# A change to a kernel

A Trainium2 kernel in raw Bass. Each change is traced through the code before it is run; then its result is given, and at the end why.

## The inputs

From the reference program:

~~~python
D_MODEL = 1024
BATCH = 1
SEQ = 512
DEPTH = 1
CHUNK = 64
Q_BLOCK = 128
EPS = 1e-6
D_FF = 2816
N_MOD = 9
CONV_WIDTH = 512
CONV_GROUPS = 8
CONV_K = 3
MLA_HEADS = 4
QK_NOPE = 128
QK_ROPE = 64
V_HEAD = 128
Q_LORA = 384
KV_LORA = 256
ROPE_THETA = 10000.0
MLA_WIDTH = MLA_HEADS * V_HEAD
MIX_WIDTH = CONV_WIDTH + MLA_WIDTH
IN_COLS = 3 * CONV_WIDTH + Q_LORA + KV_LORA + QK_ROPE
kernel_name = "hymba_conv_mla_macaron_adaln_block"
_drawn_inputs = setup_inputs
def setup_inputs(seed: int = 0) -> dict:
    key = jax.random.key(seed)
    ks = iter(jax.random.split(key, 32))
    f32 = jnp.float32
    L = DEPTH
    def nrm(shape, fan_in, scale=1.0):
        return jax.random.normal(next(ks), shape, f32) * (scale * fan_in ** -0.5)
    def gain(shape):
        return 1.0 + 0.05 * jax.random.normal(next(ks), shape, f32)
    x = jax.random.normal(next(ks), (BATCH, SEQ, D_MODEL), f32)
    c = jax.random.normal(next(ks), (BATCH, D_MODEL), f32)
    offset = jax.random.randint(next(ks), (BATCH, 1), 0, 4096)
    positions = (offset + jnp.arange(SEQ)[None, :]).astype(jnp.int32)
    return {
        "x": x,
        "c": c,
        "positions": positions,
        "ada_w": nrm((L, D_MODEL, N_MOD * D_MODEL), D_MODEL, 0.5),
        "ada_b": 0.02 * jax.random.normal(next(ks), (L, N_MOD * D_MODEL), f32),
        "norm_ffn1_g": gain((L, D_MODEL)),
        "ffn1_w1": nrm((L, D_MODEL, D_FF), D_MODEL),
        "ffn1_w3": nrm((L, D_MODEL, D_FF), D_MODEL),
        "ffn1_w2": nrm((L, D_FF, D_MODEL), D_FF),
        "norm_mix_g": gain((L, D_MODEL)),
        "w_in": nrm((L, D_MODEL, IN_COLS), D_MODEL),
        "conv_w": nrm((L, CONV_K, CONV_WIDTH), CONV_K),
        "q_norm_g": gain((L, Q_LORA)),
        "w_uq": nrm((L, Q_LORA, MLA_HEADS * (QK_NOPE + QK_ROPE)), Q_LORA),
        "kv_norm_g": gain((L, KV_LORA)),
        "w_ukv": nrm((L, KV_LORA, MLA_HEADS * (QK_NOPE + V_HEAD)), KV_LORA),
        "out_norm_g": gain((L, MIX_WIDTH)),
        "w_out": nrm((L, MIX_WIDTH, D_MODEL), MIX_WIDTH),
        "norm_ffn2_g": gain((L, D_MODEL)),
        "ffn2_w1": nrm((L, D_MODEL, D_FF), D_MODEL),
        "ffn2_w3": nrm((L, D_MODEL, D_FF), D_MODEL),
        "ffn2_w2": nrm((L, D_FF, D_MODEL), D_FF),
        "final_norm_g": gain((D_MODEL,)),
    }
def setup_inputs(seed=0):
    import zlib
    import numpy as np
    out = dict(_drawn_inputs(seed))
    spreads = {}
    factors = {'norm_ffn1_g': 6.601,
     'norm_mix_g': 2.961,
     'q_norm_g': 8.0,
     'kv_norm_g': 5.431,
     'out_norm_g': 15.742,
     'norm_ffn2_g': 8.0}
    for name, (base, spread) in spreads.items():
        noise = np.random.default_rng([zlib.crc32(name.encode()), seed]).standard_normal(out[name].shape)
        drawn = base * np.exp(spread * noise) if base else spread * noise
        out[name] = __import__('jax').numpy.asarray(drawn.astype(out[name].dtype))
    for name, factor in factors.items():
        out[name] = (out[name] * factor).astype(out[name].dtype)
    return out
~~~

## The kernel

This version passes the check below. Parts that the changes do not touch are left out, as marked.

~~~python
from contextlib import ExitStack
import math
import concourse.bass as bass
from concourse import mybir
F32 = mybir.dt.float32
F32R = mybir.dt.float32r
I32 = mybir.dt.int32
ALU = mybir.AluOpType
ACT = mybir.ActivationFunctionType
AX_X = mybir.AxisListType.X
P = 128
D_MODEL, SEQ, D_FF, N_MOD = 1024, 512, 2816, 9
CONV_WIDTH, CONV_K, HEADS = 512, 3, 4
QK_NOPE, QK_ROPE, V_HEAD, Q_LORA, KV_LORA = 128, 64, 128, 384, 256
CHUNK, EPS, ROPE_THETA = 64, 1e-6, 10000.0
DT = D_MODEL // P
TT = SEQ // P
FT = D_FF // P
CT = CONV_WIDTH // P
QT, KT = Q_LORA // P, KV_LORA // P
UW = 1024
# ... lines 22 to 26 left out
QH = QK_NOPE + QK_ROPE
KVH = QK_NOPE + V_HEAD
SCALE = float(QH) ** -0.5
U_A1 = 0
U_B1 = U_A1 + 2 * FT
U_Z = U_B1 + 3 * DT
# ... lines 33 to 38 left out
N_FFN1, N_MIX, N_KV, N_Q, N_HEAD, N_FFN2, N_FINAL = 0, 1, 2, 3, 4, 8, 9
SQ_BASE = {N_FFN1: 0, N_MIX: 8, N_KV: 16, N_Q: 18, N_FFN2: 21, N_FINAL: 29}
ADD_BASE = {N_FFN1: 0, N_MIX: 8, N_KV: 15, N_Q: 17, N_FFN2: 20, N_FINAL: 27}
SQ_TURN = {N_MIX: 0, N_KV: 1, N_Q: 2, N_FFN2: 3, N_FINAL: 4}
AP_BASE = {N_FFN1: 0, N_MIX: 8, N_KV: 16, N_Q: 18, N_HEAD: 25, N_FFN2: 29, N_FINAL: 37}
# ... lines 44 to 47 left out
K_COLS = 420
K_ALL = K_COLS + 3 * P
SQUARE = 32
QUARTERS = P // SQUARE
# ... lines 52 to 60 left out
HALF_COLS = D_MODEL // 2
# ... lines 62 to 64 left out
ADA_START = 11
LAG = 3
WARM_START, WARM_SQUARES, WARM_ROOT, WARM_NORMED, WARM_HEADS = 5, 11, 4, 14, 9
FREE = 1
def hybrid_block(nc, x, c, positions, ada_w, ada_b, norm_ffn1_g, ffn1_w1, ffn1_w3, ffn1_w2, norm_mix_g,
                 w_in, conv_w, q_norm_g, w_uq, kv_norm_g, w_ukv, out_norm_g, w_out, norm_ffn2_g,
                 ffn2_w1, ffn2_w3, ffn2_w2, final_norm_g, consts, out):
    with ExitStack() as ctx:
        def sem(name):
            return ctx.enter_context(nc.semaphore(name))
# ... lines 75 to 92 left out
        xres = at("xres", [P, DT, SEQ])
        hh_at = top[0]
        hh = at("hh", [P, DT, SEQ], F32R)
        hl_at = top[0]
        hl = at("hl", [P, DT, SEQ], F32R)
        raw = [at(f"raw{b}", [P, UW]) for b in range(2)]
        wh = [at(f"wh{b}", [P, UW], F32R) for b in range(2)]
        wl = [at(f"wl{b}", [P, UW], F32R) for b in range(2)]
        kst = at("kst", [P, K_COLS + 2])
        vcol = at("vcol", [P, V_COLS + 10])
        mods = at("mods", [P, N_MOD * DT])
# ... lines 104 to 106 left out
        a_cols = at("a_cols", [P, 3, DT])
# ... lines 108 to 114 left out
        bias_col = at("bias_col", [P, 32])
# ... lines 116 to 128 left out
        sq = at("sq", [P, 2, SEQ])
        sacc = at("sacc", [P, SEQ])
        turned = at("turned", [P, D_MODEL])
        region = -(-(top[0] - 128) // 256) * 256 + 128
        (gh, gl, ada_ring, acc), end = place(region, ("gh", [P, FT, SEQ], F32R), ("gl", [P, FT, SEQ], F32R),
                                             ("ada_ring", [P, 4, D_MODEL], F32), ("acc", [P, D_MODEL], F32))
# ... lines 135 to 143 left out
        (zkv, zq, ckh, ckl, cqh, cql), e3 = place(
            region, ("zkv", [P, KT, SEQ], F32), ("zq", [P, QT, SEQ], F32),
            ("ckh", [P, KT, SEQ], F32R), ("ckl", [P, KT, SEQ], F32R),
            ("cqh", [P, QT, SEQ], F32R), ("cql", [P, QT, SEQ], F32R))
# ... lines 148 to 162 left out
        pb = [ctx.enter_context(nc.psum_tensor(f"pb{i}", [P, SEQ], F32)) for i in range(8)]
        norm_bank = pb[7]
        ident = kst[:, K_IDENT:K_IDENT + P]
        one_col = kst[:, K_ONE:K_ONE + 1]
# ... lines 167 to 171 left out
        start_mods, tokens_squared = sem("start_mods"), sem("tokens_squared")
        vec1_landed, vec2_landed = sem("vec1_landed"), sem("vec2_landed")
        vecc_landed, vecc_turned, c_ready, start_step = sem("vecc_landed"), sem("vecc_turned"), sem("c_ready"), sem("start_step")
        bias_done, bias_ready, s_first = sem("bias_done"), sem("bias_ready"), sem("s_first")
        first_landed = [sem("first_landed0"), sem("first_landed1")]
        ada_landed = [sem(f"ada_landed{i}") for i in range(4)]
        raw_landed = [sem("raw_landed0"), sem("raw_landed1")]
        kn_landed = [sem("kn_landed0"), sem("kn_landed1")]
        hi_ready, lo_ready, unit_done = sem("hi_ready"), sem("lo_ready"), sem("unit_done")
        vec_turned, vec_ready, sigc_ready, siluc_ready = sem("vec_turned"), sem("vec_ready"), sem("sigc_ready"), sem("siluc_ready")
        cs_step, cs_ready = sem("cs_step"), sem("cs_ready")
        x_turned, x_copied = sem("x_turned"), sem("x_copied")
        ada_turned, ada_folded, ada_summed = sem("ada_turned"), sem("ada_folded"), sem("ada_summed")
        ada_direct = sem("ada_direct")
        ada_step, mods_ready, cols_ready = sem("ada_step"), sem("mods_ready"), sem("cols_ready")
        sq_ready, sq_added, sacc_clear = sem("sq_ready"), sem("sq_added"), sem("sacc_clear")
        col_done, rms_ready, rrms_ready, bc_done = sem("col_done"), sem("rms_ready"), sem("rrms_ready"), sem("bc_done")
        csq_ready, group_summed, group_rms_ready, group_r_ready = (
            sem("csq_ready"), sem("group_summed"), sem("group_rms_ready"), sem("group_r_ready"))
# ... lines 191 to 196 stand in the diff
        vh_ready, vl_ready = sem("vh_ready"), sem("vl_ready")
        q_done, ph_ready, pl_ready, q_roped = sem("q_done"), sem("ph_ready"), sem("pl_ready"), sem("q_roped")
        s_done, max_ready, nmax_ready = sem("s_done"), sem("max_ready"), sem("nmax_ready")
        exp_ready, eps_ready, ms_ready = sem("exp_ready"), sem("eps_ready"), sem("ms_ready")
        t_done, pth_ready, ptl_ready = sem("t_done"), sem("pth_ready"), sem("ptl_ready")
        pv_done, o_copied, gsq_ready = sem("pv_done"), sem("o_copied"), sem("gsq_ready")
        xg_ready, xg_turned, out_stored = sem("xg_ready"), sem("xg_turned"), sem("out_stored")
        o_scaled = [sem("even_o_scaled"), sem("odd_o_scaled")]
# ... lines 205 to 214 left out
        def cols(t, k, n=P):
            return t[:, k * n:(k + 1) * n]
# ... lines 217 to 222 left out
        HALF = DT // 2
# ... lines 224 to 231 left out
        def _(sp):
# ... lines 233 to 236 left out
            def start_load(g):
                v, half = divmod(g, 2)
                col = (D_MODEL if v == 0 else 0) + half * HALF_COLS
# ... lines 240 to 242 left out
            def load(n, par, src, width=UW):
                sp.wait_ge(lo_ready, n - 1)
                shape = list(src.shape)[1:]
                dst = raw[par][:, 0:width]
                if len(shape) == 2:
                    dst = dst.rearrange("p (k f) -> p k f", k=shape[0])
                sp.dma_start(dst, src).then_inc(raw_landed[par], 16)
            def up_units(base, f, i):
                col = sp.snap(i * P)
                load(base + 2 * i, 0, w1v[f][:, :, bass.ds(col, P)])
                load(base + 2 * i + 1, 1, w3v[f][:, :, bass.ds(col, P)])
            def down_units(base, f):
                with sp.Fori(0, DT // 2) as m:
                    for s in range(6):
                        p, kk = divmod(s, 3)
                        k0, n = B_FROM[kk], B_SPLIT[kk]
                        col = sp.snap(m * (2 * P) + p * P)
# ... lines 260 to 276 left out
            with sp.Fori(1, CT // 2 + 1) as m:
                for s in range(6):
                    p, which = divmod(s, 3)
# ... lines 280 to 338 left out
        def _(act):
            def split_hi(n, par, landed):
                act.wait_ge(raw_landed[par], landed)
                if not isinstance(n, int) or n >= 2:
                    act.wait_ge(unit_done, n - 1)
                act.activation(wh[par][:, :], raw[par][:, :], ACT.Copy).then_inc(hi_ready, 1)
            def landed(n):
                return 16 * (n // 2 + 1)
            def square(n, j, slot, src):
                if n != N_FFN1 or j >= 2:
                    act.wait_ge(sq_added, ADD_BASE[n] + j - 1)
                act.activation(sq[:, slot, :], src, ACT.Square).then_inc(sq_ready, 1)
            def root(n, width):
                act.wait_ge(col_done, n + 1)
                act.activation(rms[:, :], norm_bank[:, 0:TT], ACT.Sqrt, scale=1.0 / width,
                               bias=kst[:, K_COLS:K_COLS + 1]).then_inc(rms_ready, 1)
# ... lines 355 to 359 left out
            def norm_hi(idx, dst, shift=None):
                act.wait_ge(u_ready, idx + 1)
                if shift is None:
                    act.activation(dst, ubuf[:, idx % 3, :], ACT.Copy).then_inc(hh_ready, 1)
                else:
                    act.activation(dst, ubuf[:, idx % 3, :], ACT.Identity, bias=shift).then_inc(hh_ready, 1)
            def norm_model(n, shift_mod):
                for k in range(DT):
                    s = shift_mod * DT + k
                    norm_hi(AP_BASE[n] + k, hh[:, k, :], mods[:, s:s + 1])
            def up(base, f, first=0):
                with act.Fori(first, FT) as i:
                    act.activation(vcol[:, V_COLS + 9:V_COLS + 10], kst[:, K_COLS:K_COLS + 1], ACT.Sigmoid)
                    split_hi(base + 2 * i + 2, 0, 16 * i + landed(base + 2))
                    act.wait_ge(unit_done, base + 2 * i + 1)
                    act.wait_ge(s_ready, FREE + f * FT + i)
                    act.activation(sigb[:, :], pb[0][:, :], ACT.Sigmoid).then_inc(sig_ready, 1)
# ... lines 377 to 390 stand in the diff
                    act.wait_ge(tokens_squared, t)
                act.activation(turned[:, :], x_nat[:, t, :], ACT.Square, accum_out=ssq[:, t:t + 1]).then_inc(tokens_squared, 1)
            act.wait_ge(c_ready, 1)
            act.activation(sig_c[:, :], c_col[:, :], ACT.Sigmoid).then_inc(sigc_ready, 1)
            act.wait_ge(vec_ready, 1)
            sqrt_table(6)
            for t in range(TT):
                token_squares(t)
            act.wait_ge(tokens_squared, TT)
            act.activation(rms[:, :], ssq[:, :], ACT.Sqrt, scale=1.0 / D_MODEL, bias=kst[:, K_COLS:K_COLS + 1]).then_inc(rms_ready, 1)
            def copy_x(k):
                act.wait_ge(x_turned, k + 1)
                act.activation(xres[:, k, :], pb[X_BANK[k]][:, :], ACT.Copy).then_inc(x_copied, 1)
            def row_copy(g):
# ... lines 405 to 407 left out
                act.activation(ada_rows[0:1, :], pb[ROW_BANK[g]][0:1, :], ACT.Copy).then_inc(row_copied, 1)
# ... lines 409 to 429 left out
            act.activation(exact[:, :, :], kst2[:, :, :], ACT.Copy).then_inc(exact_ready, 1)
            act.activation(vcol[:, V_COLS + 9:V_COLS + 10], kst[:, K_COLS:K_COLS + 1], ACT.Sigmoid)
            act.wait_ge(unit_done, U_A1 + 3)
            act.activation(sigb[:, :], pb[0][:, :], ACT.Sigmoid).then_inc(sig_ready, 1)
            split_hi(U_A1 + 4, 0, landed(U_A1 + 4))
            act.wait_ge(bias_ready, 1)
            act.wait_ge(s_ready, FREE + 2)
            act.activation(sigb[:, :], pb[PLAIN_BANK[0]][:, :], ACT.Sigmoid, bias=bias_col[:, 0:1]).then_inc(sig_ready, 1)
            split_hi(U_A1 + 5, 1, landed(U_A1 + 5))
            act.wait_ge(g_ready, FREE + 1)
            act.activation(gh[:, 1, :], gbuf[:, :], ACT.Copy).then_inc(gh_ready, 1)
            act.wait_ge(g_ready, FREE + 2)
            act.activation(gh[:, 0, :], gbuf[:, :], ACT.Copy).then_inc(gh_ready, 1)
            up(U_A1, 0, 2)
            act.wait_ge(cs_step, 10)
            act.activation(cs[:, :], cs[:, :], ACT.Sin).then_inc(cs_ready, 1)
# ... lines 446 to 455 stand in the diff
                    dst = wh[1].rearrange("p (k f) -> p k f", k=DT)
                    act.activation(dst[:, :, 0:64], src, ACT.Copy)
                    act.activation(dst[:, :, 64:96], src[:, :, 32:64], ACT.Copy)
# ... lines 459 to 477 stand in the diff
            with act.Fori(0, CT // 2) as m:
                for s in range(6):
                    p, which = divmod(s, 3)
                    if which == 0:
                        act.wait_ge(unit_done, U_CONV + 6 * m + s + 1)
                        act.wait_ge(u_conv, FREE + 2 * m + p)
                        act.activation(cbuf[:, :], pb[CONV_BANKS[p][0]][:, :], ACT.Copy).then_inc(c_copied, 1)
                    split_hi(U_CONV + 6 * m + s + 2, s % 2, 48 * m + landed(U_CONV + s + 2))
            def conv_square(j):
                act.wait_ge(yc_ready, FREE + j + 1)
                act.wait_ge(sq_added, ADD_BASE[N_Q] + QT)
                if j >= 2:
                    act.wait_ge(group_summed, j - 1)
                act.activation(sq[:, j % 2, :], yc[:, j, :], ACT.Square).then_inc(csq_ready, 1)
            conv_square(0)
            conv_square(1)
            for t in range(QT):
                norm_hi(AP_BASE[N_Q] + t, cqh[:, t, :])
# ... lines 496 to 499 left out
            def head_hi(h):
# ... lines 501 to 505 left out
                src = raw[b][:, 0:QT * QH].rearrange("p (k f) -> p k f", k=QT)
# ... lines 507 to 525 left out
            def exp(h, q):
# ... lines 527 to 530 left out
                act.activation(probs[:, h % 2, P_OFF[i]:P_OFF[i + 1]], pb[3 + q % 2][:, 0:P * (i + 1)], ACT.Exp,
                               scale=SCALE, bias=nmax_s[:, e:e + 1], accum_out=rsum[:, TT * h + i:TT * h + i + 1]).then_inc(exp_ready, 1)
# ... lines 533 to 564 left out
            def conv_root():
                act.wait_ge(group_summed, CT)
                act.activation(group_rms.rearrange("p j t g -> p (j t g)"), pb[4][:, 0:2 * CT * TT], ACT.Sqrt, scale=1.0 / (CONV_WIDTH // 8),
                               bias=kst[:, K_COLS:K_COLS + 1]).then_inc(group_rms_ready, 1)
# ... lines 569 to 622 left out
            with act.Fori(0, DT // 2 - 1) as m:
                for s in range(6):
                    p, kk = divmod(s, 3)
# ... lines 626 to 629 left out
                    if kk == 2:
                        act.activation(xg[:, bass.ds(2 * m + p, 1), :], xres[:, bass.ds(2 * m + p, 1), :], ACT.Copy,
                                       scale=vcol[:, bass.ds(2 * m + p + V_GFIN, 1)]).then_inc(xg_ready, 1)
            for s in range(6):
                p, kk = divmod(s, 3)
# ... lines 635 to 644 left out
            for g in range(1, DT, 2):
                half, t = divmod(g, TT)
                act.wait_ge(xg_turned, g + 1)
                act.activation(o_nat[:, t, half * SEQ:(half + 1) * SEQ], pb[OUT_BANK[g]][:, :], ACT.Copy,
                               scale=rrms[:, t:t + 1]).then_inc(o_scaled[1], 1)
        @block.tensor
        def _(pe):
            def three(o, pairs, start, stop, check=False):
                last = None
                for j, (sh, sl, mh, ml) in enumerate(pairs):
                    for t, (a, b) in enumerate(((sh, mh), (sh, ml), (sl, mh))):
                        last = pe.matmul(o, a, b, start=start and j == 0 and t == 0,
                                         stop=stop and j == len(pairs) - 1 and t == 2)
                return last
            def unit(n):
                pe.wait_ge(lo_ready, n + 1)
# ... lines 661 to 665 left out
            def norm_sum(n, src, applied):
                if n >= 1:
                    pe.wait_ge(u_ready, applied)
                for t in range(TT):
                    last = pe.matmul(norm_bank[:, t:t + 1], src[:, t * P:(t + 1) * P], one_col, start=True, stop=True)
                last.then_inc(col_done, 1)
            def norm_sum_last(n, slot, applied):
                pe.wait_ge(u_ready, applied)
                pe.wait_ge(sq_added, ADD_BASE[n] + DT - 1)
                for t in range(TT):
                    pe.matmul(norm_bank[:, t:t + 1], cols(sacc, t), one_col, start=t == 0, stop=False, skip_group_check=True)
                pe.wait_ge(sq_ready, SQ_BASE[n] + DT)
                for t in range(TT):
                    last = pe.matmul(norm_bank[:, t:t + 1], cols(sq[:, slot, :], t), one_col, start=False, stop=True, skip_group_check=True)
                last.then_inc(col_done, 1)
            def norm_spread(n):
                pe.wait_ge(rrms_ready, n + 1)
                for t in range(TT):
                    last = pe.matmul(cols(norm_bank, t), rrms[:, t:t + 1].to_broadcast([P, P]), ident, start=True, stop=True)
                last.then_inc(bc_done, 1)
# ... lines 686 to 691 stand in the diff
                        if not 0 <= kb < DT:
                            continue
                        if kb == 0:
                            unit(base + b)
                        pe.wait_ge(hl_ready, hbase + kb + 1)
                        last = three(pb[b][:, :], [(cols(wh[b], kb), cols(wl[b], kb), hh[:, kb, :], hl[:, kb, :])],
                                     kb == 0, kb == DT - 1)
                        if kb == DT - 1:
                            last.then_inc(unit_done, 1)
            def up_tile(base, f, i, n_norm):
                unit(base + 2 * i)
                pe.wait_ge(s_ready, FREE + f * FT + i)
                h_product(pb[0][:, :], 0, AP_BASE[n_norm]).then_inc(unit_done, 1)
                unit(base + 2 * i + 1)
                pe.wait_ge(g_ready, FREE + f * FT + i)
                h_product(pb[1][:, :], 1, AP_BASE[n_norm]).then_inc(unit_done, 1)
            def down(base, f, n_norm, first, last_pair):
                with pe.Fori(first, last_pair) as m:
                    for s in range(6):
                        p, kk = divmod(s, 3)
# ... lines 712 to 808 left out
            second_steps(1, range(HALF - 2))
            start_sum(3)
            second_steps(1, range(HALF - 2, HALF))
            pe.wait_ge(mods_ready, 2)
            second_steps(0, range(HALF, DT), True).then_inc(unit_done, 1)
            second_steps(1, range(HALF, DT)).then_inc(unit_done, 1)
# ... lines 815 to 819 left out
            with pe.Fori(0, (FT - 4) // 3) as j:
                for t in range(3):
                    up_tile(U_A1, 0, 3 * j + t + 2, N_FFN1)
                mod_columns(j + 2)
            up_tile(U_A1, 0, FT - 2, N_FFN1)
            up_tile(U_A1, 0, FT - 1, N_FFN1)
            down(U_B1, 0, N_MIX, 0, 2)
# ... lines 827 to 845 stand in the diff
            with pe.Fori(0, CT // 2) as m:
                for s in range(6):
                    p, which = divmod(s, 3)
                    unit(U_CONV + 6 * m + s)
                    if which == 2:
                        pe.wait_ge(yc_ready, FREE + 2 * m + p)
                    h_product(pb[CONV_BANKS[p][which]][:, :], s % 2, AP_BASE[N_MIX]).then_inc(unit_done, 1)
            norm_spread(N_Q)
            pe.wait_ge(kr_roped, 1)
            pe.matmul(pb[5][:, :], kst[:, K_DUP:K_DUP + P], rope[:, :], start=True, stop=True).then_inc(kr_dup, 1)
            def v_unit(k):
                unit(U_V + k)
                if k == 0:
                    pe.wait_ge(yc_ready, FREE + CT)
                for t in range(TT):
                    last = three(pb[t][:, :], [(ckh[:, k, t * P:(t + 1) * P], ckl[:, k, t * P:(t + 1) * P],
                                                wh[k % 2][:, 0:HEADS * V_HEAD], wl[k % 2][:, 0:HEADS * V_HEAD])],
                                 k == 0, k == KT - 1)
# ... lines 864 to 901 left out
            def scores(h, q):
# ... lines 903 to 913 left out
                bank = pb[3 + q % 2]
# ... lines 915 to 1054 left out
            turn_back(7, range(HALF)).then_inc(xg_turned, 1)
        @block.vector
        def _(dve):
            def split_lo(n, par):
                dve.wait_ge(hi_ready, n + 1)
                dve.tensor_tensor(wl[par][:, :], raw[par][:, :], wh[par][:, :].bitcast(F32), ALU.subtract).then_inc(lo_ready, 1)
            def clear_sum(n, previous):
                dve.wait_ge(col_done, previous + 1)
                dve.memset(sacc[:, :], 0.0).then_inc(sacc_clear, 1)
            def add_square(n, j, slot):
                dve.wait_ge(sq_ready, SQ_BASE[n] + j + 1)
                dve.wait_ge(sacc_clear, SQ_TURN[n] + 1)
                dve.wait_ge(sq_added, ADD_BASE[n] + j)
                dve.tensor_tensor(sacc[:, :], sacc[:, :], sq[:, slot, :], ALU.add).then_inc(sq_added, 1)
            def inverse(n, spread=True):
                dve.wait_ge(rms_ready, n + 1)
                if n >= 1:
                    dve.wait_ge(bc_done, SPREAD[n] if spread else SPREAD[N_FFN2] + 1)
# ... lines 1073 to 1079 stand in the diff
                    dve.wait_ge(hh_ready, idx + 1)
                    u = ubuf[:, idx % 3, :]
                    if shift is None:
                        dve.tensor_tensor(lo_t, u, hi_t.bitcast(F32), ALU.subtract).then_inc(hl_ready, 1)
                    else:
                        dve.scalar_tensor_tensor(out=lo_t, in0=u, scalar=shift, in1=hi_t.bitcast(F32),
                                                 op0=ALU.add, op1=ALU.subtract).then_inc(hl_ready, 1)
                dve.wait_ge(bc_done, n + 1)
                for j, (src, gain, shift, hi_t, lo_t) in enumerate(tiles):
                    idx = base + j
                    if idx >= 3:
                        dve.wait_ge(hl_ready, idx - 2)
                    dve.scalar_tensor_tensor(out=ubuf[:, idx % 3, :], in0=src, scalar=gain, in1=norm_bank[:, :],
                                             op0=ALU.mult, op1=ALU.mult).then_inc(u_ready, 1)
# ... lines 1094 to 1099 stand in the diff
                    if j >= 2:
                        lo(j - 2)
# ... lines 1102 to 1111 stand in the diff
                if k == first:
                    dve.wait_ge(ada_turned, v)
                    dve.tensor_scalar(acc[:, :], src, silu_c[:, k:k + 1], None, ALU.mult).then_inc(ada_step, 1)
                else:
                    dve.scalar_tensor_tensor(out=acc[:, :], in0=src, scalar=silu_c[:, k:k + 1], in1=acc[:, :],
                                             op0=ALU.mult, op1=ALU.add).then_inc(ada_step, 1)
            def fold(v, steps):
                dve.wait_ge(ada_step, steps)
                dve.wait_ge(ada_folded, v)
                dve.transpose(turned[:, :], acc[:, :]).then_inc(ada_turned, 1)
                dve.wait_ge(ada_turned, v + 1)
                dve.wait_ge(ada_summed, v)
                dve.tensor_reduce(folded[:, :], turned.rearrange("p (b c) -> p b c", c=SQUARE), AX_X,
                                  ALU.add).then_inc(ada_folded, 1)
            def mod_bias(v, col):
                dve.wait_ge(ada_summed, v + 1)
                for g in range(QUARTERS):
                    rows = slice(SQUARE * g, SQUARE * (g + 1))
                    sums = pb[4][rows, 0:D_MODEL // SQUARE].rearrange("p (k g) -> p k g", g=QUARTERS)[:, :, g]
                    last = dve.tensor_tensor(mods[rows, bass.ds(col, DT)], sums, vcol[rows, bass.ds(col, DT)], ALU.add)
                last.then_inc(mods_ready, 1)
            def up_tile(base, f, i, early=None, middle=None):
                split_lo(base + 2 * i + 2, 0)
                if early is not None:
# ... lines 1136 to 1138 left out
                dve.tensor_tensor(sbuf[:, :], sigb[:, :], pb[0][:, :], ALU.mult).then_inc(s_ready, 1)
                if middle is not None:
                    middle()
                dve.wait_ge(unit_done, base + 2 * i + 2)
                dve.wait_ge(s_ready, FREE + f * FT + i + 1)
                dve.wait_ge(gl_ready, FREE + f * FT + i)
                dve.tensor_tensor(gbuf[:, :], sbuf[:, :], pb[1][:, :], ALU.mult).then_inc(g_ready, 1)
                split_lo(base + 2 * i + 3, 1)
                dve.wait_ge(gh_ready, f * FT + i + 1)
                dve.tensor_tensor(gl[:, bass.ds(i, 1), :], gbuf[:, :].unsqueeze(1), gh[:, bass.ds(i, 1), :].bitcast(F32),
                                  ALU.subtract).then_inc(gl_ready, 1)
            def update(d, bank, gate, done, upd):
                dve.wait_ge(unit_done, done)
# ... lines 1152 to 1158 stand in the diff
                        d = 2 * m + p
                        update(d, 2 + p, half_gates[:, f, bass.ds(d, 1)], base + 6 * m + s + 1, upd)
                        if p < sums:
# ... lines 1162 to 1167 stand in the diff
            dve.memset(sacc[:, :], 0.0).then_inc(sacc_clear, 1)
            for j, free in enumerate((s_ready, g_ready, gl_ready, u_conv, conv_step, yc_ready)):
                dve.memset(vcol[:, V_COLS + j:V_COLS + j + 1], 0.0).then_inc(free, 1)
            for j, (free, n) in enumerate(((sq_ready, DT), (sq_added, DT), (ada_step, ADA_START),
                                           (ada_turned, 2), (ada_folded, 2), (ada_summed, 2), (col_done, 1))):
                dve.memset(spare[:, j:j + 1], 0.0).then_inc(free, n)
            for j, (free, n) in enumerate(((hi_ready, 2), (lo_ready, 2), (raw_landed[0], 16), (raw_landed[1], 16))):
                dve.memset(bias_col[:, 8 + j:9 + j], 0.0).then_inc(free, n)
# ... lines 1176 to 1202 left out
            def start_chunk(g, k):
                v, half = divmod(g, 2)
                n = ADA_DONE[g] + ADA_ON_DVE[g].index(k)
                src = ada_start[:, DT * v + k, half * HALF_COLS:(half + 1) * HALF_COLS]
                part = acc[:, half * HALF_COLS:(half + 1) * HALF_COLS]
# ... lines 1208 to 1216 left out
            def start_mod(g):
                v, half = divmod(g, 2)
                col = (DT if v == 0 else 0) + HALF * half
# ... lines 1220 to 1300 left out
            def ada_steps(j, ks):
                for k in ks:
                    ada(j + 2, k, ada_ring[:, k % 4, :], ada_landed[k % 4], 32 * j + 16 * (k // 4 + 1),
                        DT * j + (ADA_START + k))
            with dve.Fori(0, (FT - 4) // 3) as j:
                up_tile(U_A1, 0, 3 * j + 2, middle=lambda: ada_steps(j, (0, 1, 2)))
                ada_steps(j, (3,))
                up_tile(U_A1, 0, 3 * j + 3, middle=lambda: ada_steps(j, (4, 5, 6)))
                ada_steps(j, (7,))
                up_tile(U_A1, 0, 3 * j + 4, early=lambda: fold(j + 2, DT * j + (ADA_START + DT)))
                mod_bias(j + 2, j * DT + 2 * DT)
            up_tile(U_A1, 0, FT - 2, middle=angles)
            up_tile(U_A1, 0, FT - 1, middle=reduced)
            dve.wait_ge(mods_ready, N_MOD - 1)
            for which, mod, gain in ((1, 4, V_GMIX), (2, 7, V_G2)):
                dve.scalar_tensor_tensor(out=a_cols[:, which, :], in0=mods[:, mod * DT:(mod + 1) * DT], scalar=1.0,
                                         in1=vcol[:, gain:gain + DT], op0=ALU.add, op1=ALU.mult).then_inc(cols_ready, 1)
            def half_gate(f, mod):
                dve.tensor_scalar(half_gates[:, f, :], mods[:, mod * DT:(mod + 1) * DT], 0.5, None, ALU.mult).then_inc(cols_ready, 1)
            half_gate(0, 2)
            dve.wait_ge(cols_ready, 5)
            late = N_MOD - 3
            def last_mod():
                mod_bias(N_MOD - 1, (N_MOD - 1) * DT)
                dve.wait_ge(mods_ready, N_MOD)
# ... lines 1326 to 1345 stand in the diff
                    lo = wl[1].rearrange("p (k f) -> p k f", k=DT)
                    dve.tensor_tensor(lo[:, :, 0:64], src, hi[:, :, 0:64], ALU.subtract)
                    dve.tensor_tensor(lo[:, :, 64:96], src[:, :, 32:64], hi[:, :, 64:96], ALU.subtract)
                    dve.tensor_tensor(lo[:, :, 96:128], src[:, :, 0:32], hi[:, :, 96:128], ALU.subtract).then_inc(lo_ready, 1)
                else:
                    split_lo(n, n % 2)
                if j < KT:
# ... lines 1353 to 1362 stand in the diff
            inverse(N_Q)
            with dve.Fori(0, CT // 2) as m:
                for s in range(6):
                    p, which = divmod(s, 3)
                    i = 2 * m + p
                    banks = CONV_BANKS[p]
                    if which == 1:
                        dve.wait_ge(c_copied, i + 1)
                        dve.wait_ge(unit_done, U_CONV + 6 * m + s + 1)
                        dve.wait_ge(conv_step, FREE + 3 * i)
                        dve.tensor_tensor(ubufc[:, :], cbuf[:, :], pb[banks[1]][:, :], ALU.mult).then_inc(u_conv, 1)
                    if which == 2:
                        def tap(k):
                            return vcol[:, bass.ds(i + (V_CONV + CT * k), 1)]
                        dve.wait_ge(u_conv, FREE + i + 1)
                        dve.wait_ge(yc_ready, FREE + i)
                        dve.tensor_scalar(cacc[:, :], ubufc[:, :], tap(2), None, ALU.mult).then_inc(conv_step, 1)
# ... lines 1380 to 1390 left out
            def head_lo(h):
                b = h % 2
                dve.wait_ge(hi_ready, U_H + h + 1)
                src = raw[b][:, 0:QT * QH].rearrange("p (k f) -> p k f", k=QT)
                whf = wh[b][:, :].bitcast(F32)
                def part(t, lo_, hi_):
# ... lines 1397 to 1450 left out
            def head_mean(h):
                sums = slice(TT * h, TT * (h + 1))
# ... lines 1453 to 1588 left out
~~~

## The check

Each version is built for the chip and then run in the instruction-level simulator with its race detector on. The run must end, and the outputs must be finite and agree with the reference within bounds. A version can fail by a data race, a semaphore race, a deadlock, NaN or inf, wrong values, a read of memory that it has not written, or a refusal by the build. The simulator fills memory that was never written with NaN and refuses most reads of bytes that still belong to an earlier tile.

## Change 1, to the kernel above

~~~diff
--- before.py
+++ after.py
@@ -191,6 +191,9 @@
         u_ready, hh_ready, hl_ready = sem("u_ready"), sem("hh_ready"), sem("hl_ready")
         sig_ready, s_ready, g_ready, gh_ready, gl_ready = sem("sig_ready"), sem("s_ready"), sem("g_ready"), sem("gh_ready"), sem("gl_ready")
         x_upd = sem("x_upd")
+        plain_hi, plain_lo, plain_used = sem("plain_hi"), sem("plain_lo"), sem("plain_used")
+        share_step, share_done, share_copied, zm_ready = sem("share_step"), sem("share_done"), sem("share_copied"), sem("zm_ready")
+        norm_kept = sem("norm_kept")
         zkv_copied, zq_copied = sem("zkv_copied"), sem("zq_copied")
         kr_roped, kr_dup, krh_ready, krl_ready = sem("kr_roped"), sem("kr_dup"), sem("krh_ready"), sem("krl_ready")
         c_copied, u_conv, conv_step, yc_ready = sem("c_copied"), sem("u_conv"), sem("conv_step"), sem("yc_ready")
@@ -377,14 +380,32 @@
                     split_hi(base + 2 * i + 3, 1, 16 * i + landed(base + 2))
                     act.wait_ge(g_ready, FREE + f * FT + i + 1)
                     act.activation(gh[:, bass.ds(i, 1), :], gbuf[:, :].unsqueeze(1), ACT.Copy).then_inc(gh_ready, 1)
+            def plain_part(dst, d, which):
+                act.activation(dst[:, bass.ds(d, 1), :], xres[:, bass.ds(d, 1), :], ACT.Copy,
+                               scale=a_cols[:, which, bass.ds(d, 1)]).then_inc(plain_hi, 1)
             def down(base, n, upd, final=False):
-                with act.Fori(0, DT // 2) as m:
+                act.wait_ge(cols_ready, 4)
+                with act.Fori(0, DT // 2 - 1) as m:
                     for s in range(6):
                         p, kk = divmod(s, 3)
                         if kk == 2:
                             act.wait_ge(x_upd, upd + 2 * m + p + 1)
                             square(n, 2 * m + p, (SQ_BASE[n] + p) % 2, xres[:, bass.ds(2 * m + p, 1), :])
                         split_hi(base + 6 * m + s + 2, s % 2, 48 * m + landed(base + s + 2))
+                        if kk == 2:
+                            plain_part(hh, 2 * m + p, 1)
+                for s in range(6):
+                    d = DT - 2 + s // 3
+                    last = base + 3 * (DT - 2) + s + 2
+                    if s == 2:
+                        act.wait_ge(x_upd, upd + d + 1)
+                        square(n, d, (SQ_BASE[n] + d) % 2, xres[:, d, :])
+                    split_hi(last, s % 2, landed(last))
+                    if s == 5:
+                        act.wait_ge(x_upd, upd + d + 1)
+                        square(n, d, (SQ_BASE[n] + d) % 2, xres[:, d, :])
+                    if s % 3 == 2:
+                        plain_part(hh, d, 1)
             def token_squares(t):
                 act.wait_ge(x_landed[t], 16)
                 if t > 0:
@@ -446,10 +467,21 @@
             sqrt_table(7)
             down(U_B1, N_MIX, 0)
             root(N_MIX, D_MODEL)
-            norm_model(N_MIX, 3)
+            for k in range(DT):
+                act.wait_ge(plain_used, k + 1)
+                norm_hi(AP_BASE[N_MIX] + k, hh[:, k, :], mods[:, 3 * DT + k:3 * DT + k + 1])
+                if k == 3:
+                    act.activation(turned[:, 0:SEQ], norm_bank[:, :], ACT.Copy).then_inc(norm_kept, 1)
+                    split_hi(U_Z + 2, 0, landed(U_Z + 2))
+                if k == 5:
+                    split_hi(U_Z + 3, 1, landed(U_Z + 3))
+            split_hi(U_Z + 4, 0, landed(U_Z + 4))
+            act.wait_ge(share_copied, 1)
             for j in range(KT + QT + 1):
                 n = U_Z + j + 2
-                if j + 2 == KT + QT:
+                if j < 3:
+                    pass
+                elif j + 2 == KT + QT:
                     act.wait_ge(raw_landed[1], landed(n))
                     act.wait_ge(unit_done, n - 1)
                     src = raw[1][:, 0:DT * QK_ROPE].rearrange("p (k f) -> p k f", k=DT)
@@ -459,19 +491,20 @@
                     act.activation(dst[:, :, 96:128], src[:, :, 0:32], ACT.Copy).then_inc(hi_ready, 1)
                 else:
                     split_hi(n, n % 2, landed(n))
-                act.wait_ge(unit_done, U_Z + j + 1)
                 if j < KT:
-                    act.activation(zkv[:, j, :], pb[j][:, :], ACT.Copy).then_inc(zkv_copied, 1)
+                    act.wait_ge(zm_ready, j + 1)
+                    act.activation(zkv[:, j, :], zkv[:, j, :], ACT.Identity, bias=bias_col[:, 2 + j:3 + j]).then_inc(zkv_copied, 1)
                     act.wait_ge(zkv_copied, j + 1)
                     square(N_KV, j, (SQ_BASE[N_KV] + j) % 2, zkv[:, j, :])
                 elif j < KT + QT:
                     q = j - KT
+                    act.wait_ge(unit_done, U_Z + j + 1)
                     act.activation(zq[:, q, :], pb[j][:, :], ACT.Copy).then_inc(zq_copied, 1)
                     act.wait_ge(zq_copied, q + 1)
                     square(N_Q, q, (SQ_BASE[N_Q] + q) % 2, zq[:, q, :])
-                if j == KT:
+                if j == KT + 1:
                     root(N_KV, KV_LORA)
-                if j == KT + 1:
+                if j == KT + 2:
                     for t in range(KT):
                         norm_hi(AP_BASE[N_KV] + t, ckh[:, t, :])
             root(N_Q, Q_LORA)
@@ -686,6 +719,30 @@
             def warm(n, bank=6):
                 for _ in range(n):
                     pe.matmul(pb[bank][:, 0:3 * P], exact[:, 0, :], exact[:, :, :], start=True, stop=True)
+            def plain_step(base, b, k, ph, pl, bank, lo_base):
+                if k == 0:
+                    unit(base + b)
+                pe.wait_ge(plain_lo, lo_base + k + 1)
+                last = three(bank[:, :], [(cols(wh[b], k), cols(wl[b], k), ph[:, k, :], pl[:, k, :])], k == 0, k == DT - 1)
+                if k == DT - 1:
+                    last.then_inc(unit_done, 1)
+                elif b == 1:
+                    last.then_inc(plain_used, 1)
+            def share_columns(turn_):
+                pe.wait_ge(share_step, 16 * (turn_ + 1))
+                for b in range(2):
+                    last = pe.matmul(pb[6][:, b:b + 1], acc[:, b * P:(b + 1) * P], one_col, start=True, stop=True)
+                last.then_inc(share_done, 1)
+            def old_sums(n, applied):
+                pe.wait_ge(u_ready, applied)
+                pe.wait_ge(sq_added, ADD_BASE[n] + DT - 1)
+                for t in range(TT):
+                    pe.matmul(norm_bank[:, t:t + 1], cols(sacc, t), one_col, start=t == 0, stop=False, skip_group_check=True)
+            def last_sums(n, slot):
+                pe.wait_ge(sq_ready, SQ_BASE[n] + DT)
+                for t in range(TT):
+                    last = pe.matmul(norm_bank[:, t:t + 1], cols(sq[:, slot, :], t), one_col, start=False, stop=True, skip_group_check=True)
+                last.then_inc(col_done, 1)
             def first_pair(base, hbase):
                 for k in range(DT + LAG):
                     for b, kb in ((0, k), (1, k - LAG)):
@@ -827,19 +884,28 @@
             mod_columns(N_MOD - 1)
             down(U_B1, 0, N_MIX, 2, DT // 2)
             pe.wait_ge(exact_ready, 1)
-            warm(WARM_SQUARES)
-            norm_sum_last(N_MIX, (SQ_BASE[N_MIX] + DT - 1) % 2, AP_BASE[N_MIX])
-            warm(WARM_ROOT)
+            old_sums(N_MIX, AP_BASE[N_MIX])
+            def z_step(b, k):
+                plain_step(U_Z, b, k, hh, hl, pb[b], 0)
+            z_step(0, 0)
+            z_step(0, 1)
+            last_sums(N_MIX, (SQ_BASE[N_MIX] + DT - 1) % 2)
+            z_step(0, 2)
+            z_step(0, 3)
+            share_columns(0)
             norm_spread(N_MIX)
-            warm(WARM_NORMED)
-            first_pair(U_Z, AP_BASE[N_MIX])
+            for k in range(HALF):
+                z_step(1, k)
+                z_step(0, HALF + k)
+            for k in range(HALF, DT):
+                z_step(1, k)
             for j in range(2, KT + QT + 1):
                 unit(U_Z + j)
                 h_product(pb[j][:, :], j % 2, AP_BASE[N_MIX]).then_inc(unit_done, 1)
-                if j == KT:
+                if j == KT + 1:
                     pe.wait_ge(sq_added, ADD_BASE[N_KV] + KT)
                     norm_sum(N_KV, sacc, AP_BASE[N_KV])
-                if j == KT + 1:
+                if j == KT + 2:
                     norm_spread(N_KV)
             pe.wait_ge(sq_added, ADD_BASE[N_Q] + QT)
             norm_sum(N_Q, sacc, AP_BASE[N_Q])
@@ -1073,7 +1139,7 @@
                 dve.reciprocal(rrms[:, :], rms[:, :]).then_inc(rrms_ready, 1)
                 if not spread:
                     dve.wait_ge(rrms_ready, n + 1)
-            def apply(n, base, tiles, middle=None):
+            def apply(n, base, tiles, middle=None, among=None):
                 def lo(j):
                     src, gain, shift, hi_t, lo_t = tiles[j]
                     idx = base + j
@@ -1094,6 +1160,8 @@
                     if middle is None:
                         if j >= 1:
                             lo(j - 1)
+                        if among is not None and j in among:
+                            among[j]()
                         continue
                     if j == 2:
                         middle()
@@ -1102,10 +1170,10 @@
                 if middle is not None:
                     lo(len(tiles) - 2)
                 lo(len(tiles) - 1)
-            def apply_model(n, which, shift_mod, middle=None):
+            def apply_model(n, which, shift_mod, middle=None, among=None):
                 apply(SPREAD[n], AP_BASE[n], [(xres[:, k, :], a_cols[:, which, k:k + 1],
                                        mods[:, shift_mod * DT + k:shift_mod * DT + k + 1], hh[:, k, :], hl[:, k, :])
-                                      for k in range(DT)], middle)
+                                      for k in range(DT)], middle, among)
             def ada(v, k, src, landed_sem, landed_value, steps, first=0):
                 dve.wait_ge(landed_sem, landed_value)
                 dve.wait_ge(ada_step, steps)
@@ -1152,7 +1220,24 @@
                 xd = xres[:, bass.ds(d, 1), :]
                 dve.scalar_tensor_tensor(out=xd, in0=pb[bank][:, :].unsqueeze(1), scalar=gate, in1=xd,
                                          op0=ALU.mult, op1=ALU.add).then_inc(x_upd, 1)
-            def down_pair(base, f, n, upd, m, splits=6, sums=2, behind=None):
+            def plain_rest(d, which, hi_t, lo_t, hi_base):
+                dve.wait_ge(plain_hi, hi_base + d + 1)
+                dve.scalar_tensor_tensor(out=lo_t[:, d, :], in0=xres[:, d, :], scalar=a_cols[:, which, d:d + 1],
+                                         in1=hi_t[:, d, :].bitcast(F32), op0=ALU.mult, op1=ALU.subtract).then_inc(plain_lo, 1)
+            def share(n, b, shift_mod, turn_):
+                dve.wait_ge(raw_landed[b], 16 * (n // 2 + 1))
+                part = acc[:, b * P:(b + 1) * P]
+                for k in range(DT):
+                    src, col = raw[b][:, k * P:(k + 1) * P], mods[:, shift_mod * DT + k:shift_mod * DT + k + 1]
+                    if k == 0:
+                        dve.tensor_scalar(part, src, col, None, ALU.mult).then_inc(share_step, 1)
+                    else:
+                        dve.wait_ge(share_step, 16 * turn_ + DT * b + k)
+                        dve.scalar_tensor_tensor(out=part, in0=src, scalar=col, in1=part, op0=ALU.mult, op1=ALU.add).then_inc(share_step, 1)
+            def share_copy(turn_):
+                dve.wait_ge(share_done, turn_ + 1)
+                dve.tensor_copy(bias_col[:, 2 + 2 * turn_:4 + 2 * turn_], pb[6][:, 0:2]).then_inc(share_copied, 1)
+            def down_pair(base, f, n, upd, m, splits=6, sums=2, behind=None, plain=False):
                 for s in range(6):
                     p, kk = divmod(s, 3)
                     if kk == 2:
@@ -1162,6 +1247,8 @@
                             add_square(n, 2 * m + p, (SQ_BASE[n] + p) % 2)
                     if s < splits:
                         split_lo(base + 6 * m + s + 2, s % 2)
+                    if kk == 2 and plain:
+                        plain_rest(2 * m + p, 1, hh, hl, 0)
                     if behind is not None and s in behind:
                         behind[s]()
             dve.memset(kst[:, K_COLS:K_COLS + 1], EPS).then_inc(vec_ready, 1)
@@ -1326,20 +1413,30 @@
                 half_gate(1, N_MOD - 1)
             down_pair(U_B1, 0, N_MIX, 0, 0, behind={0: lambda: ada_steps(late, (0, 1)), 1: lambda: ada_steps(late, (2, 3)),
                                                     2: lambda: ada_steps(late, (4,)), 3: lambda: ada_steps(late, (5, 6)),
-                                                    4: lambda: (ada_steps(late, (7,)), fold(N_MOD - 1, DT * late + (ADA_START + DT)))})
-            down_pair(U_B1, 0, N_MIX, 0, 1)
-            down_pair(U_B1, 0, N_MIX, 0, 2, behind={0: last_mod})
-            down_pair(U_B1, 0, N_MIX, 0, DT // 2 - 1, sums=1)
+                                                    4: lambda: (ada_steps(late, (7,)), fold(N_MOD - 1, DT * late + (ADA_START + DT)))}, plain=True)
+            down_pair(U_B1, 0, N_MIX, 0, 1, plain=True)
+            down_pair(U_B1, 0, N_MIX, 0, 2, behind={0: last_mod}, plain=True)
+            down_pair(U_B1, 0, N_MIX, 0, DT // 2 - 1, sums=1, plain=True,
+                      behind={3: lambda: share(U_Z, 0, 3, 0), 4: lambda: share(U_Z + 1, 1, 3, 0)})
             inverse(N_MIX)
-            apply_model(N_MIX, 1, 3)
+            share_copy(0)
+            apply_model(N_MIX, 1, 3, among={4: lambda: split_lo(U_Z + 2, 0)})
+            split_lo(U_Z + 3, 1)
+            split_lo(U_Z + 4, 0)
+            dve.wait_ge(norm_kept, 1)
+            for j in range(KT):
+                dve.wait_ge(unit_done, U_Z + j + 1)
+                dve.tensor_tensor(zkv[:, j, :], pb[j][:, :], turned[:, 0:SEQ], ALU.mult).then_inc(zm_ready, 1)
             for j in range(KT + QT + 1):
                 n = U_Z + j + 2
                 if j == 0:
                     clear_sum(N_KV, N_MIX)
-                if j == KT + 1:
+                if j == KT + 2:
                     apply(SPREAD[N_KV], AP_BASE[N_KV], [(zkv[:, t, :], vcol[:, V_KVG + t:V_KVG + t + 1], None, ckh[:, t, :], ckl[:, t, :])
                                                 for t in range(KT)])
-                if j + 2 == KT + QT:
+                if j < 3:
+                    pass
+                elif j + 2 == KT + QT:
                     dve.wait_ge(hi_ready, n + 1)
                     src = raw[1][:, 0:DT * QK_ROPE].rearrange("p (k f) -> p k f", k=DT)
                     hi = wh[1].rearrange("p (k f) -> p k f", k=DT).bitcast(F32)
@@ -1353,10 +1450,12 @@
                     add_square(N_KV, j, (SQ_BASE[N_KV] + j) % 2)
                 elif j < KT + QT:
                     q = j - KT
-                    if q == 0:
+                    if q == 1:
                         inverse(N_KV)
                         clear_sum(N_Q, N_KV)
-                    add_square(N_Q, q, (SQ_BASE[N_Q] + q) % 2)
+                        add_square(N_Q, 0, SQ_BASE[N_Q] % 2)
+                    if q >= 1:
+                        add_square(N_Q, q, (SQ_BASE[N_Q] + q) % 2)
             dve.wait_ge(unit_done, U_CONV)
             dve.wait_ge(cs_ready, 1)
             dve.tensor_tensor(rope[:, :], pb[5][:, :], cs[:, :], ALU.mult).then_inc(kr_roped, 1)
~~~

### Trace

1. Hunks in order.
- Semaphores: eight new names, among them `plain_hi`, `plain_lo`, `plain_used`, `share_step`, `norm_kept`.
- ACT `down`: waits `cols_ready` 4; loop of three trips plus an unrolled tail; `plain_part` writes `hh`.
- ACT mix part: `norm_hi` gated by `plain_used`; `norm_bank` copied to `turned[:, 0:SEQ]`; splits of U_Z+2 to U_Z+4 moved; `zkv` rescaled in place with `bias_col[:, 2:4]`; root of N_KV one turn later.
- PE helpers: `plain_step` (banks 0, 1), `share_columns` (bank 6), `old_sums`/`last_sums` (bank 7).
- PE mix part: the warm-ups and `first_pair` give way to `z_step` calls.
- DVE `apply`: gains `among`. DVE helpers: `plain_rest`, `share` (`acc`), `share_copy` (`bias_col`). DVE `down_pair` calls gain `plain=True`; `zm_ready` products; N_KV turns shifted.

2. Is the algebra the same? Units U_Z and U_Z+1 now multiply the weights by x·a_cols without the norm. DVE multiplies the bank by `turned` (the spread 1/rms), and ACT adds `bias_col`, the column sums of weight × shift. W(x·a·r + s) = r·W(x·a) + W·s, with r per token along the free axis and W·s per output row. The formula closes.

3. ACT `down` tail: are counts and slots kept? With m = 3 the old loop split unit base+18+s+2. The tail uses `base + 3 * (DT - 2) + s + 2`, the same number, and `landed(last)` equals 48·3 + landed(base+s+2) because 18 is even. Squares: trips 0 to 2 give j = 0 to 5, the tail gives 6 at s=2 and 7 at s=5. `plain_part` runs for d = 0 to 7, so `plain_hi` reaches 8. Each reads `xres` after `x_upd` ≥ d+1. For `a_cols`, which=1 is the first of three late `cols_ready` increments that end at the count 5 which DVE waits for, so 4 covers it.

4. Can ACT and DVE block each other in the last pair? DVE at s=5 updates d=7 on unit_done U_Z, splits U_Z+1, then waits `plain_hi` 8. ACT at s=5 splits U_Z+1 before it waits `x_upd` 8. Neither needs a later action of the other. `plain_rest` raises `plain_lo` to 8.

5. Does `share` read raw data at the right time? After s=3, lo_ready covers unit U_Z-1, so the loads of U_Z (needs U_Z-1) and U_Z+1 (needs U_Z) may go. `share(U_Z, 0)` precedes `split_lo(U_Z)` at s=4, and `share(U_Z + 1, 1)` precedes the split at s=5. The next load into raw[0] needs that lo_ready, issued after the reads on the FIFO DVE queue. Each part has 8 increments of `share_step`, 16 in all, which is what `share_columns(0)` waits for. `acc` was last read by the transpose in `fold` for mod 8, in the first pair on this same queue.

6. PE order up to the norm. `old_sums` opens bank 7 with `start=t == 0`; `last_sums` adds without start, after z_step(0,0) and (0,1), which write bank 0 and so leave bank 7's bits alone. The Trainium skill's PSUM page gives the clearing region as the bank and quadrants written, so bank 7's group survives. The four columns are disjoint: after the first clear, each first write overwrites and the second adds. `col_done` then releases root, `inverse`, and `norm_spread`. None of these needs `plain_used`.

7. The `z_step` run by hand. First z(0,0), z(0,1), z(0,2), z(0,3). Then for k = 0 to 3: z(1,k), z(0,4+k). Then z(1,4), z(1,5), z(1,6), z(1,7). Increments in `plain_step`:
`if k == DT - 1: last.then_inc(unit_done, 1)`
`elif b == 1: last.then_inc(plain_used, 1)`.
z(0,7) raises unit_done to U_Z+1; z(1,7) raises it to U_Z+2, in order. z(1,0) raises `plain_used` to 1, z(1,3) to 4, z(1,6) to 7. z(1,7) takes the first branch and raises only unit_done.

8. Does the consumer ask for no more than 7? ACT:
`for k in range(DT):`
`act.wait_ge(plain_used, k + 1)`.
k=0 waits 1, met by z(1,0). k=3 waits 4, met by z(1,3); the split of U_Z+2 then needs unit_done U_Z+1, met by z(0,7). k=5 waits 6; the split of U_Z+3 needs unit_done U_Z+2, met by z(1,7). k=6 waits 7, met by z(1,6). k=7 waits 8, and the total is 7.

9. Could another increment supply the eighth? `plain_used` is created by this diff, so no unchanged line can raise it, left out or not. In the diff its only `then_inc` is the `elif` in `plain_step`, and the only callers are the sixteen `z_step` calls. The initial memsets that pre-charge semaphores do not name it. The suspicion does not close: ACT stops at k=7 on every schedule.

10. What follows. ACT never issues `norm_hi` for tile 7, so `hh_ready` stays at 15. DVE's `lo(7)` waits `hh_ready` idx+1 = 16 and stops. PE goes on to unit U_Z+2: its lo_ready comes from the `among` split at j=4, but `h_product` takes `AP_BASE[N_MIX]` and, as `first_pair` does, must read the eighth tile of `hl`, which is never written. Its body is left out, but ACT's own stop needs nothing from it. ACT cannot reach root of N_KV, the conv part or any output copy, so the kernel cannot end.

11. `turned` copy at k=3. ACT reads `norm_bank` after u_ready 12, while DVE's u(4) may read the same bank: DVE's order is u(3), lo(2), u(4), lo(3), and u(4) waits only `hl_ready` 10. Nothing orders the copy against u(4). From u(5) on, DVE is behind `split_lo(U_Z + 2, 0)`, which waits for ACT's split after the copy. The PSUM page warns that ScalarE and VectorE reads of one bank at the same time collide, read against read included. Whether they overlap depends on timing: hh(3) waits for z(1,3), while u(4) starts right after lo(2). So this is a possible bank conflict, not a certain one.

12. Remaining places, briefly. `share_copy` reads bank 6 after `share_done`. The `zkv` products wait unit_done U_Z+1 and U_Z+2 and `norm_kept`, so gh under `zkv` is no longer read. The skipped turns j < 3 account for exactly the splits of U_Z+2, U_Z+3 and U_Z+4. All operands sit in memories their engines may reach.

13. Weighing. The missing eighth `plain_used` increment is certain on every schedule. The read overlap in bank 7 comes slightly earlier in time but needs overlapping reads, and two reads of the same bytes change nothing by themselves. The forecast is a hang, with ACT waiting for `plain_used` ≥ 8 at 7.

Verdict before the run: it deadlocks (chance of passing: 3 in 100).

### Result

The version failed with a data race.

~~~text
PsumBankConflict: PSUM bank conflict (core 0): Activation READ(pb7) and the earlier DVE READ(pb7) both use PSUM bank 7, partitions 0-31, and nothing orders them: the earlier instruction is DVE instruction #366 and engine Activation is only synchronized with DVE instructions through #364.
Prior Instruction I-4748 : DVE TensorScalarPtr wait:S[hl_ready]>=10 out=[dt.float32@ubuf_82_set:[[1536, 128], [1, 512]]] in=[dt.float32@xres_49_set+2048:[[4096, 128], [1, 512]], dt.float32@a_cols_64_set+12:[[24, 128], [1, 1]], dt.float32@pb7_set:[[512, 128], [1, 512]]] op0=AluOpType.mult reverse0=False op1=AluOpType.mult reverse1=False apply_transpose=False is_tensor_scalar_addr=False is_scalar_tensor_tensor=True is_tensor_tensor_scan=False negate_second_output=False  update:S[u_ready]++1
Current Instruction I-798 : ACT Activation out=[dt.float32@turned_88_set:[[1024, 128], [1, 512]]] in=[dt.float32@pb7_set:[[512, 128], [1, 512]], 0, 1, 0] func=ActivationFunctionType.Copy  update:S[norm_kept]++1
~~~

## Trying a fix

Step 11 found it: I-798 is the `norm_kept` copy, I-4748 (`hl_ready` ≥ 10) is u(4), and ACT is synchronized only through DVE #364, not #366. DVE must await `norm_kept` before u(4). Steps 7 to 9's missing eighth `plain_used` is mended too.

~~~diff
--- before.py
+++ after.py
@@ -469,5 +469,5 @@
             root(N_MIX, D_MODEL)
             for k in range(DT):
-                act.wait_ge(plain_used, k + 1)
+                act.wait_ge(plain_used, min(k + 1, DT - 1))
                 norm_hi(AP_BASE[N_MIX] + k, hh[:, k, :], mods[:, 3 * DT + k:3 * DT + k + 1])
                 if k == 3:
@@ -1421,5 +1421,5 @@
             inverse(N_MIX)
             share_copy(0)
-            apply_model(N_MIX, 1, 3, among={4: lambda: split_lo(U_Z + 2, 0)})
+            apply_model(N_MIX, 1, 3, among={3: lambda: dve.wait_ge(norm_kept, 1), 4: lambda: split_lo(U_Z + 2, 0)})
             split_lo(U_Z + 3, 1)
             split_lo(U_Z + 4, 0)
~~~

DVE now holds u(4) until the copy ends; the copy needs only u(3) and z(1,3), so no cycle forms. Tile 7 asks for seven `plain_used`; the split of `U_Z + 3` at k=5 already waits for `unit_done` U_Z+2, raised by z(1,7), so overwriting `hh` stays ordered. The remaining risk is a hidden fault in the shifted N_KV and N_Q turns, or in left-out users of `turned` and `bias_col`, which did not run in full before. Chance of passing: 80 in 100.

The patched version passed the check.

The run confirms that both edits together pass the check, though the patched version was not run on a chip. The wait on `norm_kept` cures the unordered read pair; it also holds lo(3), which does not touch bank 7, until the copy ends, and it keeps the rest of the change. It leaves the later `dve.wait_ge(norm_kept, 1)` redundant. The `plain_used` edit was not tested alone, and the hang that it mends never showed in a run.

## Why change 1 failed

The deciding rule is in the message and in the Trainium skill's PSUM page: two engines on one bank and quadrant need an order, read against read included. Before change 1, ACT's printed `norm_bank` read in this norm was `root`, ahead of the spread. On a chip the reads collide if they overlap, and the page reports an error and wrong reader data (not run).

The trace in hindsight. Step 13 went wrong. Step 11 had the exact pair, but step 13 set it aside because it "needs overlapping reads, and two reads of the same bytes change nothing by themselves". The PSUM page that step 11 cites says otherwise. The detector objects to missing order, so actual overlap was not needed. Order in the code was also decisive: the copy stands at k = 3, while the starved wait `act.wait_ge(plain_used, k + 1)` only bites at k = 7.

Steps 7 to 9 count correctly. That hang is a second fault by the code, not shown by a run, and the patched version lacks it.

Step 10 is false in one clause: the eighth tile of `hl` is written by `plain_rest`; it is only never rewritten with the normed remainder. Step 1 is wrong in one word: ACT does not rescale `zkv` with `bias_col`, it adds it as `bias`, as step 2 says; the scaling is DVE's product with `turned`.

To carry over. Two engines' accesses to one PSUM bank and quadrant, reads included, need an order, which a wait on either side can give. When a ScalarE read is added beside a VectorE loop on the same bank, find the last VectorE read that the ScalarE waits cover and the first that waits for the ScalarE read. Any VectorE read between the two is unordered with it, and the check reports that pair without actual overlap, here before the hang that a later trip would meet.
